# A change to a kernel

A Trainium2 kernel in raw Bass. Each change is traced through the code before it is run; then its result is given, and at the end why.

## The inputs

From the reference program:

~~~python
D_MODEL = 1024
BATCH = 1
SEQ = 512
DEPTH = 2
CHUNK = 64
QBLK = 128
POOL_WIDTH = D_MODEL
POOL_GROUPS = 4
POOL_GROUP = POOL_WIDTH // POOL_GROUPS
POOL_WINDOWS = (2, 4, 8, 16)
DIFF_QK_DIM = 128
DIFF_V_DIM = 2 * DIFF_QK_DIM
DIFF_HEADS = D_MODEL // DIFF_V_DIM
DIFF_QK_WIDTH = DIFF_HEADS * 2 * DIFF_QK_DIM
DIFF_V_WIDTH = DIFF_HEADS * DIFF_V_DIM
ROT_DIM = DIFF_QK_DIM // 4
ROPE_THETA = 500000.0
N_BRANCHES = 2
IN_WIDTH = POOL_WIDTH + 2 * DIFF_QK_WIDTH + DIFF_V_WIDTH + N_BRANCHES * D_MODEL
FFN_HIDDEN = -(-8 * D_MODEL // (3 * 256)) * 256
NORM_EPS = 1e-6
DEPTH_2 = 1
HEAD_DIM = 64
ROPE_THETA_2 = 10000.0
RMS_EPS = 1e-6
Q_BLOCK = 128
A_HEADS = 8
A_KV_HEADS = 2
IDX_HEADS = 4
IDX_DIM = 64
TOPK_MAX = 256
B_PATTERNS = ((128, 1), (512, 4), (2048, 16))
B_N_GROUPS = 3
B_HEADS = 8
MEM_LEN = 256
M_HEADS = 4
M_HEAD_DIM = 128
BRANCH_WIDTH = 512
N_BRANCHES_2 = 3
MOE_GROUPS = 4
EXPERTS_PER_GROUP = 4
N_EXPERTS = 16
MOE_TOPK = 2
EXPERT_HIDDEN = 512
def setup_inputs(seed=0):
    out = dict(first_inputs(seed))
    for name, value in second_inputs(seed + 1).items():
        if name != "x":
            out[name + "_2"] = value
    return out
def setup_inputs(seed=0):
    import zlib
    import numpy as np
    out = dict(_drawn_inputs(seed))
    spreads = {}
    factors = {'q_norm_g': 3.337,
     'k_norm_g': 3.983,
     'lam_k2': 2.944,
     'subln_g': 3.082,
     'pool_scale': 3.22,
     'g_mix_2': 4.435,
     'g_mem_2': 7.442,
     'b_gate_2': 4.435,
     'g_ffn_2': 3.378,
     'b_group_2': 8.0,
     'b_sub_2': 6.479,
     'g_final_2': 2.788}
    for name, (base, spread) in spreads.items():
        noise = np.random.default_rng([zlib.crc32(name.encode()), seed]).standard_normal(out[name].shape)
        drawn = base * np.exp(spread * noise) if base else spread * noise
        out[name] = jnp.asarray(drawn.astype(out[name].dtype))
    for name, factor in factors.items():
        out[name] = (out[name] * factor).astype(out[name].dtype)
    return out
~~~

## The kernel

This version passes the check below. Parts that the changes do not touch are left out, as marked.

~~~python
from contextlib import ExitStack
from math import exp as math_exp
import numpy as np
import concourse.bass as bass
from concourse import mybir
F32 = mybir.dt.float32
F32R = mybir.dt.float32r
ALU = mybir.AluOpType
ACT = mybir.ActivationFunctionType
AX = mybir.AxisListType
P = 128
SEQ = 512
TOK = SEQ // P
D = 1024
KT = D // P
LAYERS = 2
# ... lines 17 to 30 left out
MEM = 256
# ... lines 32 to 35 left out
CHUNKS = (2 * SEQ + EXPERTS * (P - 1)) // P + 1
AQ, AK, AV, IQ, IK, IW, BQ, BK, BV, MQ = 0, 512, 640, 768, 1024, 1088, 1092, 2628, 4164, 5700
# ... lines 38 to 42 left out
def host_constants():
# ... lines 44 to 49 left out
    def tiles(a):
# ... lines 51 to 70 left out
    before = (q < k).astype(np.float32)
# ... lines 72 to 74 left out
def build(nc, A, out):
    with ExitStack() as ctx:
        def sb(name, shape, dt=F32):
            return ctx.enter_context(nc.sbuf_tensor(name, shape, dt))
        def sem(name):
            return ctx.enter_context(nc.semaphore(name))
        def at(kb, name, shape, dt=F32):
            with ExitStack() as turn:
                if kb:
                    turn.enter_context(nc.sbuf_tensor("before_" + name, [P, int(kb * 256)], F32))
                return turn.enter_context(nc.sbuf_tensor(name, shape, dt))
        ident = sb("ident", [P, P])
# ... lines 87 to 90 left out
        nThi = sb("nThi", [P, KT, SEQ], F32R)
# ... lines 92 to 122 left out
        xn = at(0, "xn", [P, TOK, D])
# ... lines 124 to 127 left out
        y2 = at(0, "y2", [P, TOK, 512])
        rot = at(8, "rot", [P, 2, 2, SEQ])
        yThi = at(8, "yThi", [P, 4, SEQ], F32R)
        yTlo = at(16, "yTlo", [P, 4, SEQ], F32R)
        mask2 = at(16, "mask2", [P, SEQ])
        ast2 = at(18, "ast2", [P, 8, 96])
        merged = at(24, "merged", [P, TOK, D])
# ... lines 135 to 150 left out
        memx = at(8, "memx", [P, 2, D])
        memhi = at(48, "memhi", [P, KT, MEM], F32R)
        memlo = at(56, "memlo", [P, KT, MEM], F32R)
        km = at(64, "km", [P, 4, MEM])
        vm = at(68, "vm", [P, 2, 512])
        mqT = at(40, "mqT", [P, 4, SEQ])
        bg = at(72, "bg", [P, 512])
        wr = at(20, "wr", [P, KT, 20])
        wrhi = at(21, "wrhi", [P, KT, 20], F32R)
# ... lines 160 to 166 stand in the diff
        ch = at(30, "ch", [P, 8, EXPERTS])
# ... lines 168 to 175 left out
        xghi = at(40, "xghi", [P, KT, P], F32R)
        xglo = at(44, "xglo", [P, KT, P], F32R)
# ... lines 178 to 190 left out
        bank = [ctx.enter_context(nc.psum_tensor(f"bank{b}", [P, 512], F32)) for b in range(8)]
# ... lines 192 to 195 left out
        bank_full = [sem(f"bank_full{b}") for b in range(8)]
        bank_free = [sem(f"bank_free{b}") for b in range(8)]
        s_x = sem("x_landed")
# ... lines 199 to 203 left out
        s_mem = sem("mem_landed")
# ... lines 205 to 208 left out
        sq_done = sem("sq_done")
        ms_done = sem("ms_done")
        root_done = sem("root_done")
        xn_done = sem("xn_done")
        nhi_done = sem("nhi_done")
# ... lines 214 to 232 left out
        y_done = sem("y_done")
        stage = sem("stage")
# ... lines 235 to 248 left out
        x_final = sem("x_final")
        class Ledger:
            def __init__(self):
                self.unit = 0
                self.split = 0
                self.halves = 0
# ... lines 255 to 261 stand in the diff
            def half(self):
                self.halves += 1
                self.unit += 1
                self.released.append((first_half, self.halves))
            def full(self, b, n):
                self.unit += 1
                self.released.append((bank_full[b], n))
            def tick(self, name, k=1):
                self.n[name] = self.n.get(name, 0) + k
                return self.n[name]
        def cols(w, c0, width=512):
            v = w[:, c0:c0 + width].rearrange("(k p) n -> p k n", p=P)
            for half in range(2):
                yield [(k * width, v[:, 4 * half + k:4 * half + k + 2, :], 2, width) for k in (0, 2)]
        def units_before_groups(l):
            w = A["w_in"][l]
            for c in (0, 1, 8, 9):
                yield from cols(w, c * 512)
            pw = A["pool_w"][l].rearrange("g (k p) n -> p (g k) n", p=P)
            yield [(k * 256, pw[:, k:k + 4, :], 4, 256) for k in (0, 4)]
            for c in (2, 3, 4, 5, 6, 7, 10, 11):
                yield from cols(w, c * 512)
            for c in range(2):
                yield from cols(A["w_out"][l], c * 512)
        def units_second():
            w = A["w_in_2"][0]
            wg = A["w_gate_2"][0]
            def branch(b):
                for half in range(2):
                    yield from cols(wg, b * D + half * 512)
                    v = A["w_branch_2"][0, b].rearrange("(k p) n -> p k n", p=P)[:, :, half * 512:half * 512 + 512]
                    yield [(k * 512, v[:, k:k + 2, :], 2, 512) for k in (0, 2)]
            for g in range(3):
                for c in (BQ, BK, BV):
                    yield from cols(w, c + g * 512)
            yield from branch(1)
            yield from cols(w, AK)
            v = w[:, IK:IK + 68].rearrange("(k p) n -> p k n", p=P)
# ... lines 300 to 308 stand in the diff
        block = ctx.enter_context(nc.Block())
        @block.sync
        def _(sp):
            c = Ledger()
            def load(s, parts):
                for off, src, k, width in parts:
                    dst = raw[:, s, off:off + k * width].rearrange("p (k n) -> p k n", k=k)
                    sp.dma_start(dst, src).then_inc(raw_full[s], 16)
# ... lines 317 to 321 left out
            def group_in(s0, base, w_gate, w_up):
                for half in range(2):
# ... lines 324 to 326 left out
                    for j, w in enumerate((w_gate, w_up)):
                        src = w.rearrange("(k p) n -> p k n", p=P)[:, 4 * half:4 * half + 4, :]
                        dst = raw[:, s, :].rearrange("p (k n) -> p k n", k=4)[:, :, 256 * j:256 * j + 256]
                        sp.dma_start(dst, src).then_inc(raw_full[s], 16)
            def group_out(s, base, w_down):
                sp.wait_ge(split_done, base)
                src = w_down.rearrange("(k p) n -> p k n", p=P)
                for k in (1, 0):
                    sp.dma_start(raw[:, s, k * D:k * D + D], src[:, k, :]).then_inc(raw_full[s], 16)
            sp.dma_start(x[:, :, :], A["x"][0].rearrange("(t p) d -> p t d", p=P)).then_inc(s_x, 16)
            for l in range(LAYERS):
# ... lines 338 to 365 left out
            chunks = sp.value_load(ids[0:1, CHUNKS:CHUNKS + 1], min_val=SEQ * 2 // P, max_val=CHUNKS - 1)
# ... lines 367 to 376 left out
            for t in range(TOK):
                sp.wait_ge(out_done, t + 1)
                sp.dma_start(out[0, t * P:(t + 1) * P, :], xn[:, t, :]).then_inc(s_store, 16)
            sp.wait_ge(s_store, 16 * TOK)
        @block.gpsimd
        def _(pool):
            def rows(dst, src, s):
                pool.dma_start(dst, src).then_inc(s, 16)
# ... lines 385 to 387 left out
            rows(ident[:, :], A["c_ident"], s_const)
# ... lines 389 to 393 left out
            for l in range(LAYERS):
# ... lines 395 to 402 left out
            pool.wait_ge(mixer_done, LAYERS)
# ... lines 404 to 406 left out
            for g in (1, 2):
                pool.wait_ge(stage, g)
# ... lines 409 to 411 left out
            pool.wait_ge(stage, 3)
            rows(mask2[:, :], A["c_masks"][3], s_mask)
            pool.wait_ge(stage, 4)
# ... lines 415 to 417 left out
            pool.wait_ge(stage, 5)
            rows(memx[:, :, :], A["mem_2"][0].rearrange("(t p) d -> p t d", p=P), s_mem)
# ... lines 420 to 426 stand in the diff
            rows(rb[:, 0:4], A["b_group_2"][0].partition_broadcast(P), s_route)
            rows(rb[:, 4:20], A["b_sub_2"][0].rearrange("g e -> (g e)").partition_broadcast(P), s_route)
# ... lines 429 to 433 left out
        def slot_uses(c, tiles=4, halves=2):
            n = [c.take(j) for j in range(tiles)]
            if halves == 2:
                c.half()
            c.full(tiles - 1, n[-1])
            return n
        def groups_begin(c, n):
            before = Before()
            before.unit, before.halves, before.uses, before.n = c.unit, c.halves, list(c.uses), n
            before.h = c.n.get("h", 0)
            return before
        def groups_end(c, w):
            for g in range(w.n):
                c.released.append((first_half, w.halves + g + 1))
                c.released.append((bank_full[3], w.uses[3] + g + 1))
                if g:
                    c.released.append((bank_full[7], w.uses[7] + 2 * g))
            c.released.append((bank_full[7], w.uses[7] + 2 * w.n))
            c.unit += 3 * w.n
# ... lines 453 to 459 stand in the diff
            return j % 4, 4 + j % 2, 6 + j % 2
# ... lines 461 to 469 left out
        def _(pe):
            c = Ledger()
            def take(b):
                n = c.take(b)
                if n > 1:
                    pe.wait_ge(bank_free[b], n - 1)
                return bank[b]
# ... lines 477 to 479 left out
                return nc.tensor.matmul(o, ll, rh, start=False, stop=last)
# ... lines 481 to 489 stand in the diff
                    s = wait_unit()
                    for j in range(tiles):
                        if half == 0:
                            take(j)
                        nk = 4 if width == 512 else KT
# ... lines 495 to 500 stand in the diff
                                               whi[:, s, w0:w0 + width], wlo[:, s, w0:w0 + width],
                                               half == 0 and kk == 0, half == halves - 1 and kk == nk - 1)
                            else:
                                w0 += j * P
                                last = product(bank[j][:, 0:n], whi[:, s, w0:w0 + P], wlo[:, s, w0:w0 + P],
                                               lhi[:, k, 0:n], llo[:, k, 0:n],
                                               half == 0 and kk == 0, half == halves - 1 and kk == nk - 1)
                        if half == halves - 1:
                            last.then_inc(bank_full[j], 1)
                        elif j == tiles - 1:
                            last.then_inc(first_half, 1)
                        if half == 0 and hook:
# ... lines 513 to 526 stand in the diff
            def head_turns(z, t, views, ready):
                b = 4 + t
                take(b)
                pe.wait_ge(ready, z + 1)
                for j, v in enumerate(views):
                    last = nc.tensor.transpose(bank[b][:, j * P:j * P + P], v, ident[:, :])
                last.then_inc(bank_full[b], 1)
            def groups(n, unroll):
                w = groups_begin(c, n)
                def into(g):
                    for half in range(2):
                        first = w.unit if isinstance(g, int) and g == 0 else w.unit + 3 * g - 1
                        s = (w.unit + half if isinstance(g, int) and g == 0 else into.s + half) % RING
                        pe.wait_ge(split_done, first + half + 1)
                        for j in range(4):
                            if half == 0:
# ... lines 543 to 548 stand in the diff
                                last.then_inc(bank_full[j], 1)
                        if not half:
# ... lines 551 to 573 left out
                groups_end(c, w)
            pe.wait_ge(s_const, 16 * 6)
# ... lines 576 to 582 stand in the diff
                slot("tok")
                s = wait_unit()
                pe.wait_ge(poollo_done, KT * (l + 1))
                for t in range(TOK):
                    for gp in range(2):
                        b = 4 + (2 * t + gp) % 4
                        take(b)
# ... lines 590 to 597 left out
                def qk_turns(i):
                    def hook(t):
                        z = 4 * i + t
                        v = qy[:, z % 2, :]
                        head_turns(c.n.get("rope", 0) + z, t, [v[:, j * P:j * P + P] for j in range(4)], rope_done)
                    return hook
                slot("tok")
                slot("tok", qk_turns(0))
                slot("tok", qk_turns(1))
                slot("tok", qk_turns(2))
                slot("tok", qk_turns(3))
                slot("tok")
                c.tick("rope", 16)
                slot("tok")
                slot("tok")
                def logits(j):
                    h, i = ATT1[j]
                    w = (i + 1) * P
                    for comp in range(2):
                        b = 2 * (j % 2) + comp
                        take(b)
# ... lines 619 to 621 left out
                        nc.tensor.matmul(bank[b][:, w - P:w], ident[:, :], chunkm[:, :],
                                         start=False, stop=True).then_inc(bank_full[b], 1)
                def turn(j):
                    h, i = ATT1[j]
                    b = 4 + j % 2
                    take(b)
                    pe.wait_ge(mixed, c.n.get("mixed", 0) + j + 1)
                    for kb in range(i + 1):
                        last = nc.tensor.transpose(bank[b][:, kb * P:kb * P + P], p1[:, j % 2, 0, kb * P:kb * P + P],
                                                   ident[:, :])
                    last.then_inc(bank_full[b], 1)
                def values(j):
                    h, i = ATT1[j]
                    b = 6 + j % 2
                    take(b)
# ... lines 637 to 646 left out
                for j in range(len(ATT1)):
                    if j + 2 < len(ATT1):
                        logits(j + 2)
                    turn(j)
                    if j:
                        values(j - 1)
# ... lines 653 to 668 stand in the diff
                    head_turns(a + t, t, [pairs(v, j) for j in range(4)], rope_done)
# ... lines 670 to 675 left out
            def attention(items, q, k, v, span, vw, maxed):
                def logits(j):
                    h, i = items[j]
                    b = j % 4
                    take(b)
# ... lines 681 to 683 left out
                def turn(j):
                    h, i = items[j]
                    b = 4 + j % 2
                    take(b)
                    pe.wait_ge(exp_done, maxed + j + 1)
                    k0, w = span(i)
                    for kb in range(w // P):
                        last = nc.tensor.transpose(bank[b][:, kb * P:kb * P + P], p2[:, j % 2, kb * P:kb * P + P],
                                                   ident[:, :])
                    last.then_inc(bank_full[b], 1)
                def values(j):
                    h, i = items[j]
                    b = 6 + j % 2
                    take(b)
# ... lines 698 to 708 left out
                for j in range(len(items)):
                    if j + 3 < len(items):
                        logits(j + 3)
                    turn(j)
# ... lines 713 to 715 left out
            def lane(t, h, j, c0, w):
# ... lines 717 to 727 stand in the diff
                slot("tok")
                slot("tok", pair_turns(a, plain_pair))
                slot("tok", pair_turns(a + TOK, plain_pair))
                c.tick("rope", 2 * TOK)
                attention(DIL, lambda h, i: lane(bq, h, h // 2, i * P, P), lambda h, k0, w: lane(bk, h, h // 2, k0, w),
                          lambda h, kb: bv[:, kb, h * DH2:h * DH2 + DH2], lambda i: dil_span(g, i), DH2,
                          c.n.get("exp", 0))
                c.tick("exp", len(DIL))
            merge(1)
            a = c.n["rope"]
            slot("tok")
            slot("tok", indexer_turns(a), width=68, halves=1)
            def ik_turns(t):
                head_turns(a + TOK + t, t, [rot[:, t % 2, 1, 0:P]], rope_done)
            slot("tok", ik_turns)
            for t in range(TOK):
                pair_turns(a + 2 * TOK, plain_pair)(t)
            c.tick("rope", 3 * TOK)
            for b in range(8):
                pe.wait_ge(bank_free[b], c.uses[b])
            for i in range(1, TOK):
                for h in range(4):
                    take(h)
# ... lines 751 to 753 left out
            attention(SELA, lambda h, i: lane(aq, h, h // 2, i * P, P), lambda h, k0, w: lane(ak, h, h // 4, k0, w),
                      lambda h, kb: av[:, kb, (h // 4) * DH2:(h // 4) * DH2 + DH2], lambda i: (0, (i + 1) * P), DH2,
# ... lines 756 to 790 stand in the diff
                for k in range(KT):
                    last = product(bank[t][:, 0:20], nThi[:, k, t * P:t * P + P], nTlo[:, k, t * P:t * P + P],
                                   wrhi[:, k, :], wrlo[:, k, :], k == 0, k == KT - 1)
                last.then_inc(bank_full[t], 1)
            pe.wait_ge(member, 1)
            pe.wait_ge(s_tables, 16 * 3)
            pe.wait_ge(ones_done, 1)
            for t in range(TOK):
                take(t)
# ... lines 800 to 803 left out
            take(4)
# ... lines 805 to 808 left out
            u, U, H = list(c.uses), c.unit, c.n.get("h", 0)
            def free(b, n):
                pe.wait_ge(bank_free[b], u[b] + n)
            def gather(i, n):
                pe.wait_ge(hot_done, i + 1)
                for k in range(KT):
# ... lines 815 to 817 left out
                    for t in range(TOK):
                        last = nc.tensor.matmul(bank[b][:, (k % 4) * P:(k % 4) * P + P], xn[:, t, k * P:k * P + P],
# ... lines 820 to 822 left out
            def turn_hot(i):
                free(5, i)
                for t in range(TOK):
                    last = nc.tensor.transpose(bank[5][:, t * P:t * P + P], hot[:, t, :], ident[:, :])
# ... lines 827 to 876 left out
            chunks = pe.value_load(ids[0:1, CHUNKS:CHUNKS + 1], min_val=SEQ * 2 // P, max_val=CHUNKS - 1)
# ... lines 878 to 883 left out
            with pe.Fori(1, chunks) as i:
# ... lines 885 to 890 left out
            scatter(chunks)
        @block.scalar
        def _(act):
# ... lines 894 to 896 left out
            def split_to(u):
                while c.split < min(u, STATIC_UNITS):
                    v = c.split
                    act.wait_ge(raw_full[v % RING], 32 * (v // RING + 1))
                    if v >= RING:
# ... lines 902 to 911 stand in the diff
                for k in range(chunks):
                    b = 4 + k % 4
                    act.wait_ge(bank_full[b], c.take(b))
                    if gain is None:
                        ins = nc.scalar.activation(hi[:, k, 0:n], bank[b][:, 0:n], ACT.Copy)
                    else:
                        ins = nc.scalar.activation(hi[:, k, 0:n], bank[b][:, 0:n], ACT.Identity,
# ... lines 919 to 926 stand in the diff
                split_to(c.unit + 2)
                for j in range(tiles):
                    act.wait_ge(bank_full[j], uses[j])
                    nc.scalar.activation(outs(j), bank[j][:, 0:n], func, **more).then_inc(bank_free[j], 1)
                split_to(c.unit + 3)
            def turned(outs):
                for t in range(TOK):
                    b = 4 + t
                    act.wait_ge(bank_full[b], c.take(b))
# ... lines 936 to 982 left out
            for l in range(LAYERS):
# ... lines 984 to 1025 left out
                for j in range(len(ATT1)):
                    bs = (2 * (j % 2), 2 * (j % 2) + 1, 4 + j % 2, 6 + j % 2)
                    uses.append([(b, c.take(b)) for b in bs])
# ... lines 1029 to 1063 left out
                c.tick("neg", len(ATT1))
                act.wait_ge(ms_done, c.tick("ms"))
                nc.scalar.activation(ast1[:, 8, :], ast1[:, 7, :], ACT.Sqrt).then_inc(root_done, 1)
                left_hi(nThi)
                slot_uses(c)
# ... lines 1069 to 1075 stand in the diff
            def attention(items, span, vw, outs, masked, scale):
                uses = []
                e0 = c.n.get("exp", 0)
                for j in range(len(items)):
                    uses.append([(b, c.take(b)) for b in (j % 4, 4 + j % 2, 6 + j % 2)])
                def exps(j):
                    w = span(items[j][1])[1]
                    act.wait_ge(negmax, c.n["neg"] + j + 1)
                    src = p2[:, j % 2, 0:w] if masked else bank[j % 4][:, 0:w]
                    if not masked and j >= 2:
                        act.wait_ge(bank_full[uses[j - 2][1][0]], uses[j - 2][1][1])
                    nc.scalar.activation(p2[:, j % 2, 0:w], src, ACT.Exp, scale=scale,
# ... lines 1088 to 1099 left out
                    if j:
                        turned_weights(j - 1)
# ... lines 1102 to 1111 stand in the diff
                    split_to(c.unit + 3)
                    slot_uses(c, halves=1)
# ... lines 1114 to 1116 left out
            for g in range(3):
# ... lines 1118 to 1121 left out
                evacuate(lambda j: bv[:, j, :])
# ... lines 1123 to 1145 left out
            for i in range(1, TOK):
                for h in range(4):
                    act.wait_ge(bank_full[h], c.take(h))
                    if n >= 2:
                        act.wait_ge(relu_used, n - 1)
                    nc.scalar.activation(relu[:, h % 2, 0:(i + 1) * P], bank[h][:, 0:(i + 1) * P], ACT.Relu,
                                         scale=0.125).then_inc(bank_free[h], 1)
# ... lines 1153 to 1164 stand in the diff
            slot_uses(c)
# ... lines 1166 to 1175 stand in the diff
            nc.scalar.activation(rt[:, 1, :, :], rt[:, 0, :, :], ACT.Exp).then_inc(raised, 1)
            act.wait_ge(shifted, 3)
            nc.scalar.activation(rt[:, 9, :, 0:1], rt[:, 8, :, 0:1], ACT.Exp).then_inc(raised, 1)
            for b in range(5):
                c.take(b)
            act.wait_ge(placed, 1)
            chunks = nc.scalar.value_load(ids[0:1, CHUNKS:CHUNKS + 1], min_val=SEQ * 2 // P, max_val=CHUNKS - 1)
# ... lines 1183 to 1191 left out
            def gathered(n):
                for b in (2, 3):
                    full(b, n)
                    for k in range(4 * (b - 2), 4 * (b - 2) + 4):
                        hi = nc.scalar.activation(xghi[:, k, :], bank[b][:, (k % 4) * P:(k % 4) * P + P],
                                                  ACT.Identity, scale=gcol[:, 2 * LAYERS + 1, k:k + 1])
                    hi.then_inc(nhi_done, 1)
            def chunk(i):
# ... lines 1200 to 1205 left out
                if not isinstance(i, int):
# ... lines 1207 to 1222 left out
            gathered(1)
# ... lines 1224 to 1231 stand in the diff
            v = nc.vector
            def note(ins):
                ins.then_inc(chain, c.tick("chain") and 1)
# ... lines 1235 to 1248 left out
            def mean_roots(tiles, width):
                dve.wait_ge(sq_done, c.tick("sq", tiles))
                v.tensor_scalar(stat[:, 1, 0:tiles], stat[:, 0, 0:tiles], 1.0 / width, EPS, ALU.mult, ALU.add)\
                    .then_inc(ms_done, 1)
                dve.wait_ge(root_done, c.tick("root"))
                link(v.reciprocal(stat[:, 2, 0:tiles], stat[:, 0, 0:tiles]))
            def left_lo(hi, lo, gain=None, chunks=KT, n=SEQ):
                for k in range(chunks):
                    b = 4 + k % 4
                    c.take(b)
                    dve.wait_ge(nhi_done, c.tick("nhi"))
                    top = hi[:, k, 0:n].bitcast(F32)
                    if gain is None:
                        ins = v.tensor_tensor(lo[:, k, 0:n], bank[b][:, 0:n], top, ALU.subtract)
                    else:
                        ins = v.scalar_tensor_tensor(out=lo[:, k, 0:n], in0=bank[b][:, 0:n],
                                                     scalar=gcol[:, gain, k:k + 1], in1=top,
                                                     op0=ALU.mult, op1=ALU.subtract)
                    ins.then_inc(bank_free[b], 1)
            def norm(gain):
                mean_roots(TOK, D)
                for t in range(TOK):
                    v.tensor_scalar(xn[:, t, :], x[:, t, :], stat[:, 2, t:t + 1], None, ALU.mult).then_inc(xn_done, 1)
                left_lo(nThi, nTlo, gain)
            def add_to_x(half):
                uses = slot_uses(c)
                split_to(c.unit + 2)
                for t in range(TOK):
                    dve.wait_ge(bank_full[t], uses[t])
# ... lines 1278 to 1284 stand in the diff
                    for j in range(2):
                        dve.wait_ge(bank_free[j], w.uses[j] + g + 1)
                        dve.wait_ge(bank_full[2 + j], w.uses[2 + j] + g + 1)
                        if j == 0:
                            dve.wait_ge(hlo_done, w.h + g) if not (isinstance(g, int) and w.h + g < 1) else None
# ... lines 1290 to 1333 left out
                c.halves, c.unit, c.released[w.unit:] = w.halves, w.unit, []
# ... lines 1335 to 1341 stand in the diff
                dve.wait_ge(pad_zero, l + 1)
                for _ in range(2):
                    uses = slot_uses(c)
                    split_to(c.unit + 2)
                    for j in range(4):
                        m = c.tick("u")
                        g = (m - 1) % KT // 2
# ... lines 1349 to 1361 left out
                        v.tensor_tensor(poollo[:, (m - 1) % KT, :], win[:, 2, 16:16 + SEQ],
                                        poolhi[:, (m - 1) % KT, :].bitcast(F32), ALU.subtract).then_inc(poollo_done, 1)
# ... lines 1364 to 1375 left out
                for k in range(8):
                    b = 4 + k % 4
                    dve.wait_ge(bank_full[b], c.take(b))
# ... lines 1379 to 1472 left out
                dve.wait_ge(root_done, c.tick("root"))
# ... lines 1474 to 1484 left out
                dve.drain().then_inc(mixer_done, 1)
# ... lines 1486 to 1495 stand in the diff
                a = rot[:, t % 2, 0, 0:n].rearrange("p (h d) -> p h d", d=DH2)
                b = rot[:, t % 2, 1, 0:n].rearrange("p (h d) -> p h d", d=DH2)
                src = bank[t][:, 0:n].rearrange("p (h d) -> p h d", d=DH2)
# ... lines 1499 to 1501 left out
                note(v.tensor_tensor(a, src, row(0, DH2), ALU.mult))
                note(v.tensor_tensor(b[:, :, 0:half], src[:, :, half:DH2], row(DH2, half), ALU.mult))
                v.tensor_tensor(b[:, :, half:DH2], src[:, :, 0:half], row(DH2 + half, half), ALU.mult)\
# ... lines 1505 to 1513 left out
            def rotated_slot(n=512, halves=2, side=False, doubled=0):
                uses = slot_uses(c, halves=halves)
                split_to(c.unit + 2)
                for t in range(TOK):
                    dve.wait_ge(bank_full[t], uses[t])
                    if side:
                        dve.wait_ge(side_done, c.tick("side"))
# ... lines 1521 to 1523 left out
                    c.turns.append((bank_full[4 + t], c.take(4 + t)))
                split_to(c.unit + 3)
            def attention(items, span, vw, outs, mask, scale, result):
                uses = []
                for j in range(len(items)):
                    uses.append([(b, c.take(b)) for b in (j % 4, 4 + j % 2, 6 + j % 2)])
# ... lines 1530 to 1551 left out
                for j in range(len(items)):
# ... lines 1553 to 1556 left out
                    if mask is None:
                        dve.wait_ge(exp_done, c.n.get("exp", 0) + j + 1)
                        dve.drain().then_inc(bank_free[uses[j][0][0]], 1)
                take_result(j)
                c.tick("exp", len(items))
            def divided(items, vw):
                def result(j, o):
                    h, i = items[j]
                    link(v.reciprocal(ast2[:, 3, j:j + 1], ast2[:, 2, j:j + 1]))
                    return v.tensor_scalar(y2[:, i, h * vw:h * vw + vw], o, ast2[:, 3, j:j + 1], None, ALU.mult)
                return result
# ... lines 1568 to 1574 stand in the diff
                    dve.wait_ge(s_bg, 16 * c.tick("bg"))
                    for t in range(TOK):
                        dve.wait_ge(bank_full[t], uses[t])
# ... lines 1578 to 1583 stand in the diff
                    for t in range(TOK):
                        dve.wait_ge(sig_done, c.tick("sig"))
                        dve.wait_ge(bank_full[t], uses[t])
                        ms = merged[:, t, half * 512:half * 512 + 512]
# ... lines 1588 to 1597 left out
            for g in range(3):
# ... lines 1599 to 1608 left out
                if g < 2:
                    milestone()
# ... lines 1611 to 1635 left out
            for t in range(TOK):
                v.tensor_tensor(y2[:, t, :], Og[:, 0, 512 * t:512 * t + 512], Og[:, 2, 512 * t:512 * t + 512], ALU.add)\
                    .then_inc(y_done, 1)
            merge(1)
            milestone()
# ... lines 1641 to 1646 left out
            for i in range(1, TOK):
                w = (i + 1) * P
                sc = score[:, i % 2, 0:w]
                for h in range(4):
                    dve.wait_ge(bank_free[h], c.take(h))
# ... lines 1652 to 1668 left out
            for t in range(TOK):
                dve.drain().then_inc(y_done, 1)
            milestone()
            merge(0)
            milestone()
            dve.wait_ge(s_mem, 16)
# ... lines 1675 to 1684 stand in the diff
                dve.drain().then_inc(y_done, 1)
            merge(2)
            milestone()
# ... lines 1688 to 1698 stand in the diff
            dve.wait_ge(bank_free[3], c.uses[3])
# ... lines 1700 to 1703 left out
            def first_best(src, best, hot, seen):
                link(v.tensor_reduce(each(best, 1), src, AX.X, ALU.max))
                link(v.tensor_tensor(each(hot), src, over(each(best, 1)), ALU.is_ge))
# ... lines 1707 to 1786 left out
            chunks = v.value_load(ids[0:1, CHUNKS:CHUNKS + 1], min_val=SEQ * 2 // P, max_val=CHUNKS - 1)
# ... lines 1788 to 1797 left out
            def gathered(i):
                for k in range(2):
                    dve.wait_ge(nhi_done, N + 2 * i + k + 1)
                    for j in range(4 * k, 4 * k + 4):
                        lo = v.scalar_tensor_tensor(out=xglo[:, j, :], in0=bank[2 + k][:, (j % 4) * P:(j % 4) * P + P],
# ... lines 1803 to 1846 left out
            dve.drain().then_inc(x_final, 1)
# ... lines 1848 to 1870 left out
~~~

## The check

Each version is built for the chip and then run in the instruction-level simulator with its race detector on. The run must end, and the outputs must be finite and agree with the reference within bounds. A version can fail by a data race, a semaphore race, a deadlock, NaN or inf, wrong values, a read of memory that it has not written, or a refusal by the build. The simulator fills memory that was never written with NaN and refuses most reads of bytes that still belong to an earlier tile.

## Change 1, to the kernel above

~~~diff
--- before.py
+++ after.py
@@ -160,7 +160,7 @@
         wrlo = at(22, "wrlo", [P, KT, 20], F32R)
         rt = at(24, "rt", [P, 16, TOK, 4])
         sl = at(28, "sl", [P, TOK, 20])
-        rb = at(29, "rb", [P, 20])
+        rb = at(23, "rb", [P, 20])
         og = at(16, "og", [P, D])
         memj = at(16, "memj", [P, 2, D])
         I32 = mybir.dt.int32
@@ -255,7 +255,7 @@
                 self.uses = [0] * 8
                 self.released = []
                 self.n = {}
-                self.x = (s_x, 16)
+                self.x = [(s_x, 16)] * TOK
             def take(self, b):
                 self.uses[b] += 1
                 return self.uses[b]
@@ -300,9 +300,9 @@
             yield [(k * 68, v[:, k:k + 4, :], 4, 68) for k in (0, 4)]
             yield from cols(w, AQ)
             yield from branch(0)
+            yield from cols(w, MQ)
             yield from cols(A["w_mem_kv_2"][0], 0)
             yield from cols(A["w_mem_kv_2"][0], 512)
-            yield from cols(w, MQ)
             yield from branch(2)
             for c in range(2):
                 yield from cols(A["w_out_2"][0], c * 512)
@@ -420,7 +420,7 @@
             gate_bias(2, 0)
             pool.wait_ge(bias_used, 5)
             gate_bias(2, 1)
-            pool.wait_ge(stage, 7)
+            pool.wait_ge(stage, 6)
             rows(wr[:, :, 0:4], A["w_group_2"][0].rearrange("(k p) n -> p k n", p=P), s_route)
             for g in range(4):
                 rows(wr[:, :, 4 + 4 * g:8 + 4 * g], A["w_sub_2"][0, g].rearrange("(k p) n -> p k n", p=P), s_route)
@@ -453,7 +453,10 @@
             c.halves += w.n
             c.uses = [u + (w.n if b < 4 else 2 * w.n) for b, u in enumerate(c.uses)]
             c.tick("h", w.n)
-            c.x = (bank_free[7], c.uses[7])
+            c.x = []
+            for t in range(TOK):
+                b, turn = 4 + (2 * t + 1) % 4, (2 * t + 1) // 4
+                c.x.append((bank_free[b], c.uses[b] - 1 + turn))
         class Before:
             pass
         def att_banks(j):
@@ -481,9 +484,10 @@
             def wait_unit():
                 pe.wait_ge(split_done, c.unit + 1)
                 return c.unit % RING
-            def wait_left():
-                for b in range(4, 8):
-                    pe.wait_ge(bank_free[b], c.uses[b])
+            left_written = []
+            def wait_left(k):
+                if k < len(left_written):
+                    pe.wait_ge(*left_written[k])
             def slot(orient, hook=None, left=(nThi, nTlo), tiles=4, n=512, width=512, halves=2):
                 lhi, llo = left
                 for half in range(halves):
@@ -495,6 +499,8 @@
                         for kk in range(nk):
                             k = 4 * half + kk
                             w0 = kk * width
+                            if j == 0:
+                                wait_left(k)
                             if orient == "tok":
                                 lt = slice(j * P, j * P + P)
                                 last = product(bank[j][:, 0:width], lhi[:, k, lt], llo[:, k, lt],
@@ -513,14 +519,17 @@
                             hook(j)
                     if half == halves - 1:
                         c.full(tiles - 1, c.uses[tiles - 1])
+                        left_written.clear()
                     else:
                         c.half()
             def to_feature_major(src, tiles, ready, chunks=KT, n0=0):
+                left_written.clear()
                 for k in range(chunks):
                     b = 4 + k % 4
                     take(b)
+                    left_written.append((bank_free[b], c.uses[b]))
                     for t in range(tiles):
-                        if k == 0:
+                        if k == 0 and ready:
                             pe.wait_ge(ready, n0 + t + 1)
                         last = nc.tensor.transpose(bank[b][:, t * P:t * P + P], src[:, t, k * P:k * P + P], ident[:, :])
                     last.then_inc(bank_full[b], 1)
@@ -543,6 +552,8 @@
                                 pe.wait_ge(bank_free[j], w.uses[j] + g)
                             for kk in range(4):
                                 k, w0 = 4 * half + kk, kk * 512 + j * P
+                                if isinstance(g, int) and g == 0 and j == 0:
+                                    wait_left(k)
                                 last = product(bank[j][:, :], whi[:, s, w0:w0 + P], wlo[:, s, w0:w0 + P],
                                                nThi[:, k, :], nTlo[:, k, :], k == 0, k == KT - 1)
                             if half:
@@ -576,7 +587,6 @@
             for l in range(LAYERS):
                 to_feature_major(xn, TOK, xn_done, n0=c.n.get("xn", 0))
                 c.tick("xn", TOK)
-                wait_left()
                 slot("feat")
                 slot("feat")
                 slot("tok")
@@ -653,16 +663,13 @@
                 values(j)
                 c.tick("mixed", len(ATT1))
                 to_feature_major(M, TOK, m_done, n0=TOK * l)
-                wait_left()
                 slot("tok")
                 slot("tok")
                 to_feature_major(xn, TOK, xn_done, n0=c.n["xn"])
                 c.tick("xn", TOK)
-                wait_left()
                 groups(GROUPS1, 1)
             to_feature_major(xn, TOK, xn_done, n0=c.n["xn"])
             c.tick("xn", TOK)
-            wait_left()
             def pair_turns(a, pairs):
                 def hook(t):
                     v = rot[:, t % 2, 0, :]
@@ -717,11 +724,11 @@
                 r = DH2 * (h % 2)
                 return t[r:r + DH2, j, c0:c0 + w]
             def merge(b):
-                to_feature_major(y2, TOK, y_done, chunks=4, n0=c.n.get("y", 0))
-                c.tick("y", TOK)
-                wait_left()
                 for half in range(2):
                     slot("tok")
+                    if half == 0:
+                        to_feature_major(y2, TOK, y_done, chunks=4, n0=c.n.get("y", 0))
+                        c.tick("y", TOK)
                     slot("tok", left=(yThi, yTlo), halves=1)
             for g in range(3):
                 a = c.n["rope"]
@@ -756,35 +763,20 @@
                       c.n["exp"])
             c.tick("exp", len(SELA))
             merge(0)
-            for k in range(KT):
-                b = 4 + k % 4
-                take(b)
-                for t in range(2):
-                    if k == 0:
-                        pe.wait_ge(xn_done, c.n["xn"] + t + 1)
-                    last = nc.tensor.transpose(bank[b][:, t * P:t * P + P], memx[:, t, k * P:k * P + P], ident[:, :])
-                last.then_inc(bank_full[b], 1)
+            slot("feat")
+            to_feature_major(memx, 2, xn_done, n0=c.n["xn"])
             c.tick("xn", 2)
-            wait_left()
             slot("feat", left=(memhi, memlo), n=MEM)
             slot("tok", left=(memhi, memlo), tiles=2)
-            slot("feat")
             attention(MEMA, lambda h, i: mqT[:, h, i * P:i * P + P], lambda h, k0, w: km[:, h, k0:k0 + w],
                       lambda h, kb: vm[:, kb, h * P:h * P + P], lambda i: (0, MEM), P, c.n["exp"])
             c.tick("exp", len(MEMA))
             merge(2)
             pe.wait_ge(stage, 6)
-            for k in range(KT):
-                b = 4 + k % 4
-                take(b)
-                for t in range(TOK):
-                    last = nc.tensor.transpose(bank[b][:, t * P:t * P + P], merged[:, t, k * P:k * P + P], ident[:, :])
-                last.then_inc(bank_full[b], 1)
-            wait_left()
+            to_feature_major(merged, TOK, None)
             slot("tok")
             slot("tok")
             to_feature_major(xn, TOK, xn_done, n0=c.n["xn"])
-            wait_left()
             pe.wait_ge(wr_lo, 1)
             for t in range(TOK):
                 take(t)
@@ -902,10 +894,14 @@
                         act.wait_ge(*c.released[v - RING])
                     hi_part(v % RING, 8 * 68 if v == NARROW_UNIT else UNIT).then_inc(hi_done, 1)
                     c.split += 1
-            def norm_roots(src, tiles, junk):
+            def norm_roots(src, tiles, junk, ready):
                 for t in range(tiles):
+                    act.wait_ge(*ready[t])
+                    if t >= 2:
+                        act.wait_ge(sq_done, c.n.get("sq", 0) + t - 1)
                     nc.scalar.activation(junk(t), src[:, t, :], ACT.Square, accum_out=stat[:, 0, t:t + 1])\
                         .then_inc(sq_done, 1)
+                c.tick("sq", tiles)
                 act.wait_ge(ms_done, c.tick("ms"))
                 nc.scalar.activation(stat[:, 0, 0:tiles], stat[:, 1, 0:tiles], ACT.Sqrt).then_inc(root_done, 1)
             def left_hi(hi, gain=None, chunks=KT, n=SEQ):
@@ -919,8 +915,7 @@
                                                    scale=gcol[:, gain, k:k + 1])
                     ins.then_inc(nhi_done, 1)
             def norm(gain):
-                act.wait_ge(*c.x)
-                norm_roots(x, TOK, lambda t: xn[:, t, :])
+                norm_roots(x, TOK, lambda t: xn[:, t % 2, :], c.x)
                 left_hi(nThi, gain)
             def evacuate(outs, func=ACT.Copy, tiles=4, halves=2, n=512, **more):
                 uses = slot_uses(c, tiles, halves)
@@ -1069,7 +1064,7 @@
                 split_to(c.unit + 3)
                 uses = slot_uses(c)
                 split_to(c.unit + 3)
-                c.x = (bank_free[3], uses[3])
+                c.x = [(bank_free[t], uses[t]) for t in range(TOK)]
                 norm(2 * l + 1)
                 groups(GROUPS1, 1)
             norm(2 * LAYERS)
@@ -1102,10 +1097,11 @@
                 c.tick("neg", len(items))
                 c.tick("exp", len(items))
             def merge(b):
-                left_hi(yThi, chunks=4)
                 for half in range(2):
                     slot_uses(c)
                     split_to(c.unit + 2)
+                    if half == 0:
+                        left_hi(yThi, chunks=4)
                     for t in range(TOK):
                         act.wait_ge(bank_free[t], c.uses[t])
                         nc.scalar.activation(gbuf[:, t, :], gbuf[:, t, :], ACT.Sigmoid).then_inc(sig_done, 1)
@@ -1153,12 +1149,11 @@
                     n += 1
             attention(SELA, lambda i: (0, (i + 1) * P), DH2, lambda j: j, True, SCALE2)
             merge(0)
-            act.wait_ge(s_mem, 16)
-            norm_roots(memx, 2, lambda t: memj[:, t, :])
+            norm_roots(memx, 2, lambda t: memj[:, t, :], [(s_mem, 16)] * 2)
+            evacuate(lambda j: mqT[:, j, :])
             left_hi(memhi, 2 * LAYERS + 2, n=MEM)
             evacuate(lambda j: km[:, j, :], n=MEM)
             evacuate(lambda j: vm[:, j, :], tiles=2)
-            evacuate(lambda j: mqT[:, j, :])
             attention(MEMA, lambda i: (0, MEM), P, lambda j: j, False, SCALE_M)
             merge(2)
             left_hi(nThi)
@@ -1166,10 +1161,10 @@
             split_to(c.unit + 3)
             uses = slot_uses(c)
             split_to(c.unit + 3)
-            c.x = (bank_free[3], uses[3])
-            norm(2 * LAYERS + 1)
+            c.x = [(bank_free[t], uses[t]) for t in range(TOK)]
             act.wait_ge(s_route, 16 * 7)
             nc.scalar.activation(wrhi[:, :, :], wr[:, :, :], ACT.Copy).then_inc(wr_hi, 1)
+            norm(2 * LAYERS + 1)
             for t in range(TOK):
                 c.take(t)
             act.wait_ge(shifted, 2)
@@ -1224,8 +1219,7 @@
             chunk(0)
             with act.Fori(1, chunks) as i:
                 chunk(i)
-            act.wait_ge(x_final, 1)
-            norm_roots(x, TOK, lambda t: xn[:, t, :])
+            norm_roots(x, TOK, lambda t: xn[:, t, :], [(x_final, 1)] * TOK)
         @block.vector
         def _(dve):
             c = Ledger()
@@ -1278,7 +1272,7 @@
                     xs = x[:, t, half * 512:half * 512 + 512]
                     v.tensor_tensor(xs, bank[t][:, :], xs, ALU.add).then_inc(bank_free[t], 1)
                 split_to(c.unit + 3)
-                c.x = (bank_free[3], uses[3])
+                c.x = [(bank_free[t], uses[t]) for t in range(TOK)]
             def groups(n, unroll, weight=None):
                 w = groups_begin(c, n)
                 def hidden(g):
@@ -1335,7 +1329,7 @@
                 groups_end(c, w)
                 c.split = min(w.unit + 3 * n + 2, STATIC_UNITS)
             dve.wait_ge(s_const, 16 * 6)
-            dve.wait_ge(*c.x)
+            dve.wait_ge(*c.x[-1])
             for l in range(LAYERS):
                 norm(2 * l)
                 v.memset(win[:, :, 0:16], 0.0).then_inc(pad_zero, 1)
@@ -1486,10 +1480,10 @@
                 left_lo(nThi, nTlo)
                 add_to_x(0)
                 add_to_x(1)
-                dve.wait_ge(*c.x)
+                dve.wait_ge(*c.x[-1])
                 norm(2 * l + 1)
                 groups(GROUPS1, 1)
-                dve.wait_ge(*c.x)
+                dve.wait_ge(*c.x[-1])
             norm(2 * LAYERS)
             def rotate(t, bt, n, doubled):
                 heads = n // DH2
@@ -1568,7 +1562,6 @@
             def milestone():
                 dve.drain().then_inc(stage, 1)
             def merge(b):
-                left_lo(yThi, yTlo, chunks=4)
                 for half in range(2):
                     uses = slot_uses(c)
                     split_to(c.unit + 2)
@@ -1578,6 +1571,8 @@
                         v.tensor_tensor(gbuf[:, t, :], bank[t][:, :], bg[:, :], ALU.add).then_inc(bank_free[t], 1)
                     dve.wait_ge(bank_free[3], uses[3])
                     dve.drain().then_inc(bias_used, 1)
+                    if half == 0:
+                        left_lo(yThi, yTlo, chunks=4)
                     split_to(c.unit + 3)
                     uses = slot_uses(c, halves=1)
                     split_to(c.unit + 2)
@@ -1675,10 +1670,12 @@
             mean_roots(2, D)
             for t in range(2):
                 v.tensor_scalar(memx[:, t, :], memx[:, t, :], stat[:, 2, t:t + 1], None, ALU.mult).then_inc(xn_done, 1)
-            left_lo(memhi, memlo, 2 * LAYERS + 2, n=MEM)
-            for tiles in (4, 2, 4):
+            for tiles in (4, 4, 2):
                 slot_uses(c, tiles)
                 split_to(c.unit + 3)
+                if tiles == 4 and c.n.get("mem", 0) == 0:
+                    left_lo(memhi, memlo, 2 * LAYERS + 2, n=MEM)
+                    c.tick("mem")
             attention(MEMA, lambda i: (0, MEM), P, lambda j: j, None, SCALE_M, divided(MEMA, P))
             dve.wait_ge(bank_free[7], c.uses[7])
             for t in range(TOK):
@@ -1688,11 +1685,10 @@
             left_lo(nThi, nTlo)
             add_to_x(0)
             add_to_x(1)
-            dve.wait_ge(*c.x)
-            milestone()
-            norm(2 * LAYERS + 1)
+            dve.wait_ge(*c.x[-1])
             dve.wait_ge(wr_hi, 1)
             v.tensor_tensor(wrlo[:, :, :], wr[:, :, :], wrhi[:, :, :].bitcast(F32), ALU.subtract).then_inc(wr_lo, 1)
+            norm(2 * LAYERS + 1)
             for t in range(TOK):
                 dve.wait_ge(bank_full[t], c.take(t))
                 v.tensor_tensor(sl[:, t, :], bank[t][:, 0:20], rb[:, :], ALU.add).then_inc(bank_free[t], 1)
~~~

### Trace

1. The diff, in order:
- `rb` moves from 29 to 23 KiB.
- `c.x` becomes one pair per token tile.
- The MQ units move ahead of the memory units.
- The pool's router load waits for `stage` 6, not 7.
- `groups_end` builds `c.x` from banks 5 and 7.
- `wait_left` turns from a wait on banks 4 to 7 into a wait per `k` out of `left_written`. It is called in `slot` and in `into` for group 0.
- `to_feature_major` fills that list, and all the bare `wait_left()` calls go.
- `merge` transposes y after its first gate slot.
- The memory part projects MQ first, and `memx` and `merged` go through `to_feature_major`.
- `norm_roots` waits per tile, with junk in `xn[:, t % 2]`.
- ACT and DVE reorder their side of `merge`, of the memory part and of the router split. One `milestone()` goes.

2. Does `rb` at 23 KiB overlap a neighbour? `wrlo` starts at 22 KiB and is 8*20*4 = 640 bytes long. `rb` is 80 bytes at 23 KiB, and `rt` and `merged` start at 24 KiB. `wr`, `wrhi` and `wrlo` sit at 20, 21 and 22 KiB. All are apart.

3. Is 20 to 24 KiB free at stage 6? `yTlo` spans 16 to 24 KiB and is read by the y slots of `merge(2)`. The printed DVE milestones are two in the g loop, then after `merge(1)`, after SELA, after `merge(0)` and after `merge(2)`: the sixth comes after the last y slot's `bank_full` waits, which follow PE's reads. `memj` was written much earlier. Lines 429-433, which follow the router loads on the pool queue, are left out, so their destinations stay unjudged.

4. `c.x` after groups. t=0 gives bank 5, turn 0; t=1 gives bank 7, turn 0; t=2 gives bank 5, turn 1; t=3 gives bank 7, turn 1. The values are `uses-1` and then `uses`, matching two uses per bank in the last group. The first half of each tile is freed earlier by the same engine, whose queue the Trainium skill's PSUM page calls strict FIFO. After `add_to_x(1)` tile t uses `bank_free[t]`, whose second-half add follows the first half's. Both agree.

5. The junk squares. Square t writes slot t%2. For t=2 the wait is `sq + 1`, which is square 0 done; for t=3 it is `sq + 2`, square 1 done. The count is now ticked on ACT by 4, or by 2 for memory, as DVE does in `mean_roots`. DVE overwrites `xn` only after `root_done`, which follows all squares. What else may lie in the lower half of `xn` during groups is in omitted lines.

6. Does the new `wait_left(k)` cover an ordinary slot? `to_feature_major` records k=0..7 as banks 4,5,6,7,4,5,6,7 with rising use numbers. `left_lo` increments `bank_free[b]` on the low write, after waiting `nhi_done` for the high one. In `slot`, half 0 waits k=0..3 at j=0 and half 1 waits k=4..7; tiles j=1..3 follow in PE order. The list clears at the end, and later slots on the same operand were covered by the first. `into(0)` does the same for groups. This closes for every consumer that goes through `slot` or `groups`.

7. `merge`, first half. PE runs the gate slot, whose list is empty because nThi was consumed before, then the transposes of four chunks after `y_done`, then the y slot with k=0..3. DVE: gate adds free banks 0-3, then `bias_used`, then `left_lo(yThi)`. ACT: `left_hi(yThi)`, then `bank_free[t]` and the sigmoid. `left_hi` needs banks 4-7 full, which needs the gate slot issued and `y_done`, both already available. No cycle appears, and half 1 reuses yThi unchanged.

8. The memory part. Units are now MQ, KV 0, KV 512, and PE's slots are feat (4 tiles), feat (n=MEM), tok (2 tiles). DVE loops `(4, 4, 2)`: on the first trip "mem" is 0, so `left_lo` runs; on the second it is 1, so it is skipped. ACT evacuates mqT (40 to 48 KiB), then `left_hi(memhi)`. The orders match. `memx` is transposed after `xn_done` from n0, two tiles. `ready=None` for `merged` skips the wait, and `stage` 6 stands before it.

9. Which consumers of a transposed operand bypass `slot` and `groups`? The router does. New PE code: `to_feature_major(xn, TOK, xn_done, ...)`, then `pe.wait_ge(wr_lo, 1)`, then for each t `take(t)` and `product(bank[t][:, 0:20], nThi[:, k, ...], nTlo[:, k, ...], wrhi..., wrlo...)` for k=0..7. The bare `wait_left()` between is removed and no `wait_left(k)` stands in this loop.

10. Does another wait cover it? Transposes k=4..7 call `take(b)`, which waits for the free of k=0..3, so those four slices are ordered. Slices 4..7 are not. `take(t)` waits for banks 0-3, freed by `add_to_x(1)` before the norm.

11. Does `wr_lo` cover it? Formerly DVE raised it after `norm(2 * LAYERS + 1)`, so it followed `left_lo`. Now DVE does `dve.wait_ge(wr_hi, 1)`, the subtract with `.then_inc(wr_lo, 1)`, and only then `norm(...)`. ACT likewise raises `wr_hi` before its norm. At the router PE finds `wr_lo` already 1, so both orderings went in the same change.

12. By hand: PE issues transpose k=7 and enters t=0. It reads `nThi[:, 4]` and `nTlo[:, 4]` after only four short 20-column products. ACT may still have to write hi for k=4..7 by Identity with a gain, and DVE to follow with lo, each 512 columns. Nothing on PE waits for `nhi_done` or for `bank_free[4..7]` at their last use. The old bytes there are the transposed `merged`, so values could be wrong too, but the unordered access itself is what the race detector sees.

13. Forecast. The new per-tile waits and the merge and memory reorderings hold on the printed lines. The router products read slices 4 to 7 of `nThi` and `nTlo` with no ordering against ACT's and DVE's writes, on every schedule. That should be reported as a data race before any output is compared.

Verdict before the run: it fails with a data race (chance of passing: 3 in 100).

### Result

The version failed with a data race.

~~~text
RaceCondition: Single-core race (core 0)
READ(nThi) without proper synchronization with prior op WRITE(nThi) which is Activation instruction #1099, but this READ is only synchronized with Activation instructions through #1098.
Prior Instruction I-13103 : ACT Activation wait:S[bank_full4]>=176 out=[dt.float32r@nThi_set+2048:[[4096, 128], [1, 512]]] in=[dt.float32@bank4_set:[[512, 128], [1, 512]], 0, dt.float32@gcol_set+44:[[56, 128], [1, 1]], 0] func=ActivationFunctionType.Identity  update:S[nhi_done]++1
Current Instruction I-10153 :  PE Matmult out=[dt.float32@bank0_set:[[512, 128], [1, 20]]] in=[dt.float32r@wrhi_set+80:[[160, 128], [1, 20]], dt.float32r@nThi_set+2048:[[4096, 128], [1, 128]]] start_tensor_calc=False stop_tensor_calc=False tile_size=(128, 128) tile_position=(0, 0) 
  F
~~~

## Trying a fix

Steps 9 to 12 found it. The write is ACT's `left_hi` of slice 4 (`nThi_set+2048`, after `bank_full4>=176`), instruction #1099; the 20-column router matmul is ordered only through #1098, slice 3. The router needs `wait_left(k)`.

~~~diff
--- before.py
+++ after.py
@@ -782,4 +782,6 @@
                 take(t)
                 for k in range(KT):
+                    if t == 0:
+                        wait_left(k)
                     last = product(bank[t][:, 0:20], nThi[:, k, t * P:t * P + P], nTlo[:, k, t * P:t * P + P],
                                    wrhi[:, k, :], wrlo[:, k, :], k == 0, k == KT - 1)
~~~

At t = 0 each `wait_left(k)` waits for the bank release that follows DVE's low write, itself after `nhi_done`; tiles 1 to 3 follow on PE. The list still holds the eight pairs of the last `to_feature_major`, and no count changes. No cycle arises, since both norm sides need nothing from the router. The remaining risk is a later fault in left-out lines, such as the pool loads after stage 6 or the lifetimes around them. Chance of passing: 72 in 100.

The patched version passed the check.

The run confirms that the wait inside the router loop removes the reported race and that no second fault hid behind it in the check; the patched version was not run on a chip. The patch cures the fault and gives up no part of the change: slices 0 to 3 were already ordered by `take(b)`, so it adds order only for 4 to 7. The printed lines show no other place to mend.

## Why change 1 failed

The deciding rule, that a cross-engine read needs a wait reaching its write, comes from the message. Before the change two things protected the router products: the bare `wait_left()` in front of them, and `wr_lo`, which DVE raised after `left_lo`. The Trainium skill's architecture page calls unsynced concurrent access to the same memory a real hazard, so a chip could read the old slices; not run.

The trace in hindsight. The forecast was right. Steps 9 to 12 decided it, and they hold.

Steps 3 and 5 left omitted lines unjudged, the pool's later destinations and what shares the lower part of `xn`; step 4 relies on unprinted group code for the order of the frees. The patched version keeps these edits and the merge and memory reorderings, so its pass settles those doubts for the check. The race on `nTlo` is the same gap and is not named by the message; the same added wait closes it.

To carry over. When a blanket wait is replaced by waits inside helper functions, list every reader of the buffer that does not go through those helpers. For each, find a wait that still reaches the writes it reads, and check that a semaphore relied on for this, such as `wr_lo` here, was not moved ahead of those writes in the same change.
